# A change to a kernel

A Trainium2 kernel in Tile. Each change is traced through the code before it is run; then its result is given, and at the end why.

## The inputs

From the reference program:

~~~python
D_MODEL = 1024
BATCH = 1
SEQ = 512
DEPTH = 1
DEC_BATCH = 8
DEC_SEQ = 1
PAST_LEN = 4096
PAGE_SIZE = 128
HEAD_DIM = 64
A_HEADS = 8
A_GROUPS = ((128, 1), (512, 4), (2048, 16))
A_WIDTH = A_HEADS * HEAD_DIM
B_HEADS = D_MODEL // HEAD_DIM
B_WIDTH = B_HEADS * HEAD_DIM
DECAY_LORA = 64
AAA_LORA = 64
GATE_LORA = 160
D_FF = -(-8 * D_MODEL // (3 * 256)) * 256
ROPE_THETA = 10000.0
NORM_EPS = 1e-6
GN_EPS = 64e-5
STREAM_BLOCK = 128
A_COLS = len(A_GROUPS) * 3 * A_WIDTH
SHIFT_COLS = 3 * B_WIDTH + DECAY_LORA + AAA_LORA + GATE_LORA
IN_COLS = A_COLS + SHIFT_COLS + 2 * D_MODEL
kernel_name = 'dilated_window_rwkv7_hybrid_step'
~~~

The reference program's inputs, by name, type and shape:

~~~text
x_prompt: float32 [1, 512, 1024]
x_sample: float32 [8, 1, 1024]
cache_kv_g1: float32 [1, 8, 128, 2, 8, 64]
cache_kv_g2: float32 [1, 8, 512, 2, 8, 64]
cache_kv_g3: float32 [1, 8, 2048, 2, 8, 64]
state_shift: float32 [1, 8, 3360]
state_wkv: float32 [1, 8, 16, 64, 64]
norm_mix: float32 [1, 1024]
w_in: float32 [1, 1024, 10016]
mu_shift: float32 [1, 3360]
w0: float32 [1, 1024]
w2: float32 [1, 64, 1024]
a0: float32 [1, 1024]
a2: float32 [1, 64, 1024]
g2: float32 [1, 160, 1024]
k_k: float32 [1, 1024]
k_a: float32 [1, 1024]
r_k: float32 [1, 16, 64]
gn_w: float32 [1, 1024]
gn_b: float32 [1, 1024]
w_proj_a: float32 [1, 512, 1024]
w_proj_b: float32 [1, 1024, 1024]
w_out: float32 [1, 1024, 1024]
norm_ffn: float32 [1, 1024]
w_gate: float32 [1, 1024, 2816]
w_up: float32 [1, 1024, 2816]
w_down: float32 [1, 2816, 1024]
norm_final: float32 [1024]
~~~

## The kernel

This version passes the check below. Parts that the changes do not touch are left out, as marked.

~~~python
from contextlib import ExitStack
import numpy as np
import concourse.bass as bass
import concourse.tile as tile
from concourse import mybir
FP = mybir.dt.float32
FR = mybir.dt.float32r
I32 = mybir.dt.int32
AF = mybir.ActivationFunctionType
ALU = mybir.AluOpType
PSUM = bass.MemoryType.PSUM
DRAM = bass.MemoryType.DRAM
T = 512
NS = 8
NT = T + NS
CH = NT // 2
D = 1024
KD = D // 128
DFF = 2816
KF = DFF // 128
HB = 16
NP = HB // 2
HA = 8
C = 64
NC = T // C
TB = NT // 5
GROUPS = ((128, 1), (512, 4), (2048, 16))
PAST = 4096
RMS_EPS = 1e-6
GN_EPS = 64e-5
KAPPA = 0.5 * float(np.exp(-0.5))
NEG = -1.0e30
SHIFT0 = 4608
WAHEAD = 400
LATER = 4000
GATE0 = 7968
SLACK = 6
RATE = 1.0
def _tile_cols():
    cols = [np.arange(SHIFT0 + 3072, SHIFT0 + 3200), np.arange(SHIFT0 + 3200, SHIFT0 + 3328)]
    for g in range(3):
        for kind in range(3):
            for n in range(4):
                s = g * 1536 + kind * 512 + n * 128
                cols.append(np.arange(s, s + 128))
    for p in range(NP):
        for kind in range(3):
            s = SHIFT0 + kind * 1024 + p * 128
            cols.append(np.arange(s, s + 128))
    for n in range(16):
        s = GATE0 + n * 128
        cols.append(np.arange(s, s + 128))
    return np.stack(cols)
W_LORA, W_XG, W_ATT, W_RKV, W_GATE = 0, 1, 2, 38, 62
def _kt(w, n_out=128):
    k, n = w.shape
    return np.ascontiguousarray(
        w.reshape(k // 128, 128, n // n_out, n_out).transpose(2, 1, 0, 3)
    )
def _feat(v):
    return np.ascontiguousarray(v.reshape(-1, 128).T)
def _constants():
    c = {}
    c["ident"] = np.eye(128, dtype=np.float32)
    p = np.arange(128)
    c["bones"] = (p[:, None] // 64 == p[None, :] // 64).astype(np.float32)
    c["bsel"] = (p[:, None] // 64 == np.arange(2)[None, :]).astype(np.float32)
    s = (p % 64)[:, None]
    t = (p % 64)[None, :]
    strict = (s < t) & (p[None, :] < 64)
    incl = (s <= t) & (p[None, :] >= 64)
    wm = (strict | incl).astype(np.float32)
    c["wmask"] = np.stack([-0.5 * wm, wm], 1).astype(np.float32)
# ... lines 74 to 83 left out
    c["qinit"] = qi
    q = np.arange(128)[:, None]
    k2 = np.arange(256)[None, :]
    dist = q + 128 - k2
    m1 = np.where((dist >= 0) & (dist <= 128), 0.0, NEG)
    k1 = np.arange(128)[None, :]
    m2 = np.where(k1 <= q, 0.0, NEG)
    m3 = np.where((k1 <= q) & ((q - k1) % 4 == 0), 0.0, NEG)
# ... lines 92 to 95 left out
    pos = np.concatenate([np.arange(T), np.full(NS, PAST)]).astype(np.float32)
    ang = (pos[None, :] * freqs[:, None]).astype(np.float32).astype(np.float64)
    cos, sin = np.cos(ang), np.sin(ang)
    c["rope"] = np.stack(
# ... lines 100 to 103 left out
def _layout(x):
# ... lines 105 to 109 left out
    wk = w.reshape(KD, 128, -1)
    cols = _tile_cols()
    a["w_in"] = np.ascontiguousarray(wk[:, :, cols].transpose(2, 1, 0, 3))
    a["w_xg1"] = np.ascontiguousarray(wk[:, :, SHIFT0 + 3328:SHIFT0 + 3360].transpose(1, 0, 2))
    a["w_pa"] = _kt(f["w_proj_a"][0])
# ... lines 115 to 125 left out
    tiles = [np.arange(3072, 3200), np.arange(3200, 3328)]
# ... lines 127 to 154 left out
_OUTS = {
# ... lines 156 to 169 left out
            pr = pr.copy()
            pr[0] = o[0, :, :, :T].reshape(HA, 64, 4, 128).transpose(0, 1, 3, 2).reshape(HA, 64, T)
        keep = min(win, T)
        kvp.append(np.ascontiguousarray(pr[..., T - keep:].transpose(3, 0, 1, 2)).reshape(1, 1, keep, 2, HA, 64))
        kvs.append(np.ascontiguousarray(o[..., T:].transpose(3, 0, 1, 2)).reshape(1, NS, 1, 2, HA, 64))
    sh = r["o_shift"]
    full = np.empty((9, 3360), np.float32)
    tiles = [np.arange(3072, 3200), np.arange(3200, 3328)]
    for p in range(NP):
        for kind in range(3):
            tiles.append(np.arange(kind * 1024 + p * 128, kind * 1024 + p * 128 + 128))
    for n, c in enumerate(tiles):
        full[:, c] = sh[:, n].T
    full[:, 3328:] = sh[:32, 26].T
    wp = r["o_wkvp"].reshape(HB, 64, 64).transpose(0, 2, 1).reshape(1, 1, HB, 64, 64)
    ws = r["o_wkvs"].reshape(2, NP, NS, 64, 64).transpose(2, 1, 0, 3, 4).reshape(1, NS, HB, 64, 64)
    out += kvp
    out += [full[0:1].reshape(1, 1, 3360), wp]
    out += kvs
    out += [full[1:].reshape(1, NS, 3360), ws]
    return tuple(np.ascontiguousarray(o) for o in out)
def _bc(ap, shape):
    return ap.to_broadcast(shape)
def program(tc, I, O, dbg=None):
    nc = tc.nc
    V, S, G, E, SY = nc.vector, nc.scalar, nc.gpsimd, nc.tensor, nc.sync
    XQ = G
    ctx = ExitStack()
    uid = [0]
    def nm(s):
        uid[0] += 1
        return f"{s}_{uid[0]}"
    cp = ctx.enter_context(tc.tile_pool(name="const", bufs=1))
    wp = ctx.enter_context(tc.tile_pool(name="w", bufs=2))
    mmp = ctx.enter_context(tc.tile_pool(name="mm", bufs=4, space=PSUM))
    axp = ctx.enter_context(tc.tile_pool(name="ax", bufs=2, space=PSUM))
    chp = ctx.enter_context(tc.tile_pool(name="ch", bufs=2, space=PSUM))
    drp = ctx.enter_context(tc.tile_pool(name="dr", bufs=1, space=DRAM))
    def const(name, shape, src=None):
        t = cp.tile(shape, FP, name=name)
        G.dma_start(out=t[:], in_=I[src or name])
        return t
    def bank(pool=None, tag="ax"):
        return axp.tile([128, 512], FP, name=nm("ax"), tag="ax")
    def wload(ap, nk, cols=128):
        raw = wp.tile([128, KD, 128], FP, name=nm("raw"), tag="raw")
        hi = wp.tile([128, KD, 128], FR, name=nm("whi"), tag="whi")
        lo = wp.tile([128, KD, 128], FR, name=nm("wlo"), tag="wlo")
        pr = tc.cur_priority
        tc.cur_priority = max(0, pr - WAHEAD)
        SY.dma_start(out=raw[:, :nk, :cols], in_=ap)
        S.copy(out=hi[:, :nk, :cols], in_=raw[:, :nk, :cols])
        V.tensor_tensor(out=lo[:, :nk, :cols], in0=raw[:, :nk, :cols],
                        in1=hi[:, :nk, :cols].bitcast(FP), op=ALU.subtract)
        tc.cur_priority = pr
        return hi, lo
    def gemm_chunk(parts, c, cols=128):
        ps = mmp.tile([128, 512], FP, name=nm("mm"), tag="mm")
        sl = slice(c * CH, c * CH + CH)
        n = len(parts)
        for i, (hi, lo, xh, xl, kw, kx) in enumerate(parts):
            a = hi[:, kw, :cols]
            xa = xh[kx][:, sl] if isinstance(xh, list) else xh[:, kx, sl]
            xb = xl[kx][:, sl] if isinstance(xl, list) else xl[:, kx, sl]
            E.matmul(ps[:cols, :CH], lhsT=a, rhs=xa, start=(i == 0), stop=False)
            E.matmul(ps[:cols, :CH], lhsT=a, rhs=xb, start=False, stop=False)
            E.matmul(ps[:cols, :CH], lhsT=lo[:, kw, :cols], rhs=xa, start=False, stop=(i == n - 1))
        return ps
    def gemm_g(ap, nk, xh, xl, cols=128):
        hi, lo = wload(ap, nk, cols)
        parts = [(hi, lo, xh, xl, k, k) for k in range(nk)]
        out = []
        for c in range(2):
            out.append(gemm_chunk(parts, c, cols))
            yield
        return out
    def run(g):
        try:
            while True:
                next(g)
        except StopIteration as e:
            return e.value
    def gemm(*a):
        return run(gemm_g(*a))
    def woven(main, sides):
        acc = [0.0] * len(sides)
        alive = [True] * len(sides)
        def step(j):
            try:
                next(sides[j][0])
            except StopIteration:
                alive[j] = False
        i = 0
        for _ in main:
            i += 1
            for j, (g, first, rate) in enumerate(sides):
                if alive[j] and i >= first:
                    acc[j] += rate
                    while acc[j] >= 1 and alive[j]:
                        acc[j] -= 1
                        step(j)
# ... lines 271 to 274 left out
    def rsqrt(pool, x, shape, pre):
        y = pool.tile(shape, FP, name=nm("rsy"), tag=pre + "rsy")
        t = pool.tile(shape, FP, name=nm("rst"), tag=pre + "rst")
        V.tensor_scalar(out=y[:].bitcast(I32), in0=x.bitcast(I32), scalar1=-0.5,
                        scalar2=1597463007.0, op0=ALU.mult, op1=ALU.add)
        for _ in range(3):
            V.tensor_tensor(out=t[:], in0=y[:], in1=y[:], op=ALU.mult)
            V.tensor_tensor(out=t[:], in0=t[:], in1=x, op=ALU.mult)
            V.tensor_scalar(out=t[:], in0=t[:], scalar1=-0.5, scalar2=1.5, op0=ALU.mult, op1=ALU.add)
            V.tensor_tensor(out=y[:], in0=y[:], in1=t[:], op=ALU.mult)
        return y
# ... lines 286 to 294 left out
    ones = cp.tile([128, 1], FP, name="ones")
    V.memset(ones[:], 1.0)
    omu = cp.tile([128, 27], FP, name="omu")
    V.tensor_scalar(out=omu[:], in0=mu[:], scalar1=-1.0, scalar2=1.0, op0=ALU.mult, op1=ALU.add)
    half = cp.tile([128, 4, 8], FP, name="half")
    V.tensor_scalar_mul(out=half[:, 0:2], in0=feat[:, F_W0:F_W0 + 2], scalar1=0.5)
    V.tensor_scalar(out=half[:, 2], in0=feat[:, F_KA], scalar1=-0.5, scalar2=1.0, op0=ALU.mult, op1=ALU.add)
    V.tensor_scalar_mul(out=half[:, 3], in0=feat[:, F_KA], scalar1=0.5)
    shout = cp.tile([128, 27, 9], FP, name="shout")
    V.memset(shout[:, 26], 0.0)
    def norm_stats(pool, acc, pre):
        st = bank()
        for b in range(5):
            E.matmul(st[:TB, b:b + 1], lhsT=acc[:, b * TB:(b + 1) * TB], rhs=ones[:], start=True, stop=True)
        v = pool.tile([TB, 5], FP, name=nm("nv"), tag=pre + "nv")
        V.tensor_scalar(out=v[:], in0=st[:TB, :5], scalar1=1.0 / D, scalar2=RMS_EPS, op0=ALU.mult, op1=ALU.add)
        r = rsqrt(pool, v[:], [TB, 5], pre)
        out = []
        for b0, b1 in ((0, 3), (3, 5)):
            pb = bank()
            for b in range(b0, b1):
                E.matmul(pb[:, (b - b0) * TB:(b - b0 + 1) * TB], lhsT=_bc(r[:, b:b + 1], [TB, 128]),
                         rhs=ident[:TB, :TB], start=True, stop=True)
            out.append((b0 * TB, b1 * TB, pb))
        return out
    def sumsq(pool, acc, x, k, pre):
        if k == 0:
            S.activation(out=acc, in_=x, func=AF.Square)
        else:
            q = pool.tile([128, NT], FP, name=nm("sq"), tag=pre + "sq")
            S.activation(out=q[:], in_=x, func=AF.Square)
            V.tensor_tensor(out=acc, in0=acc, in1=q[:], op=ALU.add)
    def split(pool, hi, lo, src, tag=None):
        S.copy(out=hi, in_=src)
        V.tensor_tensor(out=lo, in0=src, in1=hi.bitcast(FP), op=ALU.subtract)
    hctx = ExitStack()
    hp_ = hctx.enter_context(tc.tile_pool(name="h", bufs=1))
    hh = hp_.tile([128, KD, NT], FR, name="hh")
    hl = hp_.tile([128, KD, NT], FR, name="hl")
    with tc.tile_pool(name="n0", bufs=1, reuse_waits="tile") as n0, tc.tile_pool(name="n0b", bufs=2) as n0b:
        xt = n0.tile([128, KD, NT], FP, name="xt")
        for k in range(KD):
            SY.dma_start(out=xt[:, k], in_=I["xT"][:, k])
        acc = n0.tile([128, NT], FP, name="acc0")
# ... lines 339 to 341 left out
        for k in range(KD):
            t = n0b.tile([128, NT], FP, name=nm("hn"), tag="hn")
# ... lines 344 to 347 left out
    def win(n):
        return gemm(I["w_in"][n], KD, hh, hl)
    def win_g(n):
        return gemm_g(I["w_in"][n], KD, hh, hl)
    def evac(out, ps, rows=128):
        for c in range(2):
            S.copy(out=out[:rows, c * CH:(c + 1) * CH], in_=ps[c][:rows, :CH])
    gp_ = hctx.enter_context(tc.tile_pool(name="gate", bufs=2, reuse_waits="tile"))
    ep = hctx.enter_context(tc.tile_pool(name="early", bufs=1, reuse_waits="tile"))
    OAD = drp.tile([128, 4, NT], FP, name="OAD")
    OTD = drp.tile([128, 4, 3, T], FP, name="OTD")
    GTD = drp.tile([128, NP, NT], FP, name="GTD")
    BVD = drp.tile([128, NP, T], FP, name="BVD")
    OBD = drp.tile([128, NP, NT], FP, name="OBD")
    TAD = drp.tile([128, KD, NT], FP, name="TAD")
    GBD = drp.tile([128, KD, NT], FP, name="GBD")
    sp = hctx.enter_context(tc.tile_pool(name="sat", bufs=1, reuse_waits="tile"))
    def full(tag, bufs=1, dt=FP):
        return ep.tile([128, NT], dt, name=nm(tag), tag=tag, bufs=bufs)
    sg = ep.tile([128, 6, NP, NS], FP, name="sg")
    bvs = ep.tile([128, NP, NS], FP, name="bvs")
    gts = ep.tile([128, NP, NS], FP, name="gts")
    def attention():
        st = ExitStack()
        ap = st.enter_context(tc.tile_pool(name="att", bufs=1, reuse_waits="tile"))
        ap2 = st.enter_context(tc.tile_pool(name="att2", bufs=2, reuse_waits="tile"))
        rope = ap.tile([128, 2, NT], FP, name="rope")
        G.dma_start(out=rope[:], in_=I["rope"])
        amask = ap.tile([128, 512], FP, name="amask")
        G.dma_start(out=amask[:], in_=I["amask"])
        stat = sp.tile([128, 3, 2, 4, HA], FP, name="stat")
        late = []
        for g in range(3):
            dil = GROUPS[g][1]
            w0 = W_ATT + g * 12
            Q, K = [], []
            sga = sp.tile([128, 3, 4, NS], FP, name=nm("sga"), tag="sga", bufs=2)
            VT = ap2.tile([128, 4, HA, 64], FP, name=nm("VT"), tag="VT", bufs=2)
            for kind in range(3):
                for n in range(4):
                    ps = win(w0 + kind * 4 + n)
                    raw = ap2.tile([128, NT], FP, name=nm("raw"), tag="raw")
                    evac(raw, ps)
                    if kind < 2:
                        sw = ap2.tile([128, NT], FP, name=nm("sw"), tag="sw")
# ... lines 393 to 397 left out
                        qk = ap2.tile([128, NT], FP, name=nm("qk"), tag=f"qk{kind}", bufs=5)
# ... lines 399 to 401 left out
                            def cl(t):
                                return t[:, :T].rearrange("p (l r) -> p r l", r=4)
# ... lines 404 to 411 left out
                    else:
# ... lines 413 to 416 left out
                        for b in range(4):
                            cols = raw[:, b * 128:b * 128 + 128] if g == 0 else raw[:, b:T:4]
                            E.transpose(pt[:, b * 128:(b + 1) * 128], cols, ident[:])
                        S.copy(out=VT[:, :, 2 * n:2 * n + 2].rearrange("p b h d -> p b (h d)"),
                               in_=pt[:].rearrange("p (b x) -> p b x", b=4))
                    V.tensor_copy(out=sga[:, kind, n], in_=src[:, T:])
            for hp in range(4):
                nb = 7 if g == 0 else 4
                PT = ap2.tile([128, 2, 7, 128], FP, name=nm("PT"), tag="PT", bufs=1)
                for h2 in range(2):
                    h = 2 * hp + h2
                    r0 = h2 * 64
                    q, k = Q[hp][r0:r0 + 64], K[hp][r0:r0 + 64]
                    kw = 256 if g == 0 else 128
                    sm = ap2.tile([128, 4, kw], FP, name=nm("sm"), tag="sm", bufs=2)
                    nmx = ap2.tile([128, 4], FP, name=nm("nmx"), tag="nmx", bufs=4)
                    per = 512 // kw
                    for b0 in range(0, 4, per):
                        ps = bank()
                        for b in range(b0, b0 + per):
                            o = (b - b0) * kw
                            qb = q[:, b * 128:b * 128 + 128]
                            if g:
                                E.matmul(ps[:, o:o + 128], lhsT=qb, rhs=k[:, b * 128:b * 128 + 128], start=True, stop=True)
                                lo, m0 = 0, 256 if g == 1 else 384
                            elif b:
                                E.matmul(ps[:, o:o + 256], lhsT=qb, rhs=k[:, (b - 1) * 128:(b + 1) * 128], start=True, stop=True)
                                lo, m0 = 0, 0
                            else:
                                E.matmul(ps[:, o + 128:o + 256], lhsT=qb, rhs=k[:, 0:128], start=True, stop=True)
                                lo, m0 = 128, 128
                            V.tensor_tensor_reduce(out=sm[:, b, lo:], in0=ps[:, o + lo:o + kw],
                                                   in1=amask[:, m0:m0 + kw - lo], scale=1.0, scalar=-3.0e38,
                                                   op0=ALU.add, op1=ALU.max, accum_out=stat[:, g, 0, b, h:h + 1])
                    V.tensor_scalar_mul(out=nmx[:], in0=stat[:, g, 0, :, h], scalar1=-0.125)
                    for b in range(4):
                        lo = 128 if (g == 0 and b == 0) else 0
                        S.activation(out=sm[:, b, lo:], in_=sm[:, b, lo:], func=AF.Exp, scale=0.125,
                                     bias=nmx[:, b:b + 1], accum_out=stat[:, g, 1, b, h:h + 1])
                    blks = ([(0, 128)] + [(b, o) for b in range(1, 4) for o in (0, 128)]) if g == 0 else \
                        [(b, 0) for b in range(4)]
                    for i0 in range(0, nb, 4):
# ... lines 459 to 463 left out
                        V.tensor_copy(out=PT[:, h2, i0:i0 + m].rearrange("p a b -> p (a b)"), in_=ps[:, :m * 128])
                po = bank()
                for b in range(4):
                    for h2 in range(2):
                        h = 2 * hp + h2
                        o = po[h2 * 64:h2 * 64 + 64, b * 128:(b + 1) * 128]
                        if g == 0 and b:
                            E.matmul(o, lhsT=VT[:, b - 1, h], rhs=PT[:, h2, 2 * b - 1], start=True, stop=False)
                            E.matmul(o, lhsT=VT[:, b, h], rhs=PT[:, h2, 2 * b], start=False, stop=True)
                        else:
                            E.matmul(o, lhsT=VT[:, b, h], rhs=PT[:, h2, b], start=True, stop=True)
                ot = ap2.tile([128, T], FP, name=nm("ot"), tag="ot")
                if g == 0:
                    S.copy(out=ot[:], in_=po[:])
                else:
                    S.copy(out=ot[:].rearrange("p (l r) -> p r l", r=4),
                           in_=po[:].rearrange("p (r l) -> p r l", r=4))
                XQ.dma_start(out=OTD[:, hp, g], in_=ot[:])
            late.append(sample_group(g, sga))
# ... lines 483 to 486 left out
    so = sp.tile([128, 3, 66], FP, name="so")
    first = sp.tile([128, 1], FP, name="first")
    G.dma_start(out=first[:], in_=I["first"])
    def sample_group(g, sga):
        ps = bank()
# ... lines 492 to 494 left out
        sv = sp.tile([128, 3, 64], FP, name=nm("sv"), tag="sv")
# ... lines 496 to 498 left out
        sc = sp.tile([128, 65], FP, name=nm("sc"), tag="sc")
        KR = 8
        for c in range(0, 64, KR):
            kt = sp.tile([128, KR, 64], FP, name=nm("kt"), tag="kt", bufs=2)
# ... lines 503 to 506 left out
        t = sp.tile([128, 64], FP, name=nm("st"), tag="st")
        V.tensor_tensor(out=t[:], in0=sv[:, 1], in1=sv[:, 0], op=ALU.mult)
        V.tensor_reduce(out=sc[:, 64:65], in_=t[:], op=ALU.add, axis=mybir.AxisListType.X)
        V.tensor_reduce(out=so[:, g, 64:65], in_=sc[:], op=ALU.max, axis=mybir.AxisListType.X)
        nmx = sp.tile([128, 1], FP, name=nm("snm"), tag="snm")
        V.tensor_scalar_mul(out=nmx[:], in0=so[:, g, 64:65], scalar1=-0.125)
        S.activation(out=sc[:], in_=sc[:], func=AF.Exp, scale=0.125, bias=nmx[:])
        V.tensor_scalar(out=sc[:, 64:65], in0=sc[:, 64:65], scalar1=first[:], scalar2=None, op0=ALU.mult)
        V.tensor_reduce(out=so[:, g, 65:66], in_=sc[:], op=ALU.add, axis=mybir.AxisListType.X)
        for c in range(0, 64, KR):
            vt = sp.tile([128, KR, 64], FP, name=nm("vt"), tag="kt", bufs=2)
# ... lines 518 to 521 left out
        V.scalar_tensor_tensor(out=so[:, g, 0:64], in0=sv[:, 2], scalar=sc[:, 64:65], in1=so[:, g, 0:64],
                               op0=ALU.mult, op1=ALU.add)
    def sample_merge():
        yield
        e = sp.tile([128, 4], FP, name="sme")
        V.tensor_tensor(out=e[:, 3:4], in0=so[:, 0, 64:65], in1=so[:, 1, 64:65], op=ALU.max)
        V.tensor_tensor(out=e[:, 3:4], in0=e[:, 3:4], in1=so[:, 2, 64:65], op=ALU.max)
        V.tensor_scalar(out=e[:, 0:3], in0=so[:, :, 64], scalar1=e[:, 3:4], scalar2=None, op0=ALU.subtract)
        S.activation(out=e[:, 0:3], in_=e[:, 0:3], func=AF.Exp, scale=0.125)
        V.tensor_scalar(out=so[:, 0], in0=so[:, 0], scalar1=e[:, 0:1], scalar2=None, op0=ALU.mult)
        for g in (1, 2):
            V.scalar_tensor_tensor(out=so[:, 0], in0=so[:, g], scalar=e[:, g:g + 1], in1=so[:, 0],
                                   op0=ALU.mult, op1=ALU.add)
        V.tensor_copy(out=so[:, 0, 64:65], in_=e[:, 3:4])
        s1 = sp.tile([64, 66], FP, name="s1")
        V.tensor_copy(out=s1[:], in_=so[64:128, 0])
        mx = sp.tile([64, 4], FP, name="smx")
        V.tensor_tensor(out=mx[:, 0:1], in0=so[:64, 0, 64:65], in1=s1[:, 64:65], op=ALU.max)
        V.tensor_tensor(out=mx[:, 1:2], in0=so[:64, 0, 64:65], in1=mx[:, 0:1], op=ALU.subtract)
        V.tensor_tensor(out=mx[:, 2:3], in0=s1[:, 64:65], in1=mx[:, 0:1], op=ALU.subtract)
        S.activation(out=mx[:, 1:3], in_=mx[:, 1:3], func=AF.Exp, scale=0.125)
        V.tensor_scalar(out=s1[:], in0=s1[:], scalar1=mx[:, 2:3], scalar2=None, op0=ALU.mult)
        os_ = sp.tile([64, 66], FP, name="os")
        V.scalar_tensor_tensor(out=os_[:], in0=so[:64, 0], scalar=mx[:, 1:2], in1=s1[:], op0=ALU.mult, op1=ALU.add)
        V.reciprocal(out=mx[:, 3:4], in_=os_[:, 65:66])
        V.tensor_scalar(out=os_[:, :64], in0=os_[:, :64], scalar1=mx[:, 3:4], scalar2=None, op0=ALU.mult)
        yield
        ps = bank()
        E.transpose(ps[:64, :64], os_[:, :64], ident[:64, :64])
        oas = sp.tile([128, 32], FP, name="oas")
# ... lines 552 to 555 left out
    def gate_tile(n):
        ps = yield from win_g(W_GATE + n)
        t = gp_.tile([128, NT], FP, name=nm("gt"), tag="g")
        for c in range(2):
            S.activation(out=t[:, c * CH:(c + 1) * CH], in_=ps[c][:, :CH], func=AF.Tanh, scale=0.5)
        return t
    def gate_b(n):
        t = yield from gate_tile(8 + n)
        G.dma_start(out=GBD[:, n], in_=t[:])
    def gates_a():
# ... lines 566 to 571 left out
        for n in range(KD):
            t = yield from gate_tile(n)
            pa = yield from gemm_g(I["w_pa"][n], 4, oa[:4], oa[4:])
            for c in range(2):
                sl = slice(c * CH, (c + 1) * CH)
                V.scalar_tensor_tensor(out=t[:, sl], in0=t[:, sl], scalar=1.0, in1=pa[c][:, :CH], op0=ALU.add, op1=ALU.mult)
            G.dma_start(out=TAD[:, n], in_=t[:])
    def rwkv(late, stat):
        st = ExitStack()
        rp = st.enter_context(tc.tile_pool(name="rw", bufs=1, reuse_waits="tile"))
        r2 = st.enter_context(tc.tile_pool(name="rw2", bufs=2, reuse_waits="tile"))
        Ex = rp.tile([128, NC, C + 1], FP, name="E")
        V.memset(Ex[:, :, 0:1], 1.0)
        QI = []
        for i in range(1):
            q = rp.tile([128, NC, 64], FP, name=f"QI{i}")
            G.dma_start(out=q[:, :, 32:64], in_=I["qinit"])
            QI.append(q)
        def shift(ps, n, tag, rows=128, bufs=1):
            pb = full("pb", 2)
            x = full(tag, bufs)
            for c in range(2):
                sl = slice(c * CH, (c + 1) * CH)
                S.copy(out=pb[:rows, sl], in_=ps[c][:rows, :CH])
                S.activation(out=x[:rows, sl], in_=ps[c][:rows, :CH], func=AF.Copy, scale=omu[:rows, n:n + 1])
            V.scalar_tensor_tensor(out=x[:rows, 1:T], in0=pb[:rows, 0:T - 1], scalar=mu[:rows, n:n + 1],
                                   in1=x[:rows, 1:T], op0=ALU.mult, op1=ALU.add)
# ... lines 599 to 602 left out
        LW = ep.tile([128, NT], FR, name="LW")
        LA = ep.tile([128, NT], FR, name="LA")
        XGh = full("kkn", 1, FR)
        XGl = full("r", 1, FR)
        XS = full("v", 1, FR)
# ... lines 608 to 611 left out
        V.tensor_tensor(out=LW[64:], in0=th[:64], in1=LW[:64].bitcast(FP), op=ALU.subtract)
        S.copy(out=LA[:64], in_=x[64:])
        S.copy(out=LA[64:], in_=x[64:])
        V.tensor_tensor(out=LA[64:], in0=x[64:], in1=LA[64:].bitcast(FP), op=ALU.subtract)
# ... lines 616 to 618 left out
        V.tensor_scalar(out=t[:], in0=t[:], scalar1=0.5, scalar2=0.5, op0=ALU.mult, op1=ALU.add)
# ... lines 620 to 623 left out
        V.tensor_scalar(out=t[:32], in0=t[:32], scalar1=0.5, scalar2=0.5, op0=ALU.mult, op1=ALU.add)
        S.copy(out=XS[0:32], in_=t[:32])
        S.copy(out=XS[64:96], in_=t[:32])
        V.tensor_tensor(out=XS[32:64], in0=t[:32], in1=XS[0:32].bitcast(FP), op=ALU.subtract)
        XQ.dma_start(out=O["o_shift"][:, 0:2], in_=shout[:, 0:2])
        XQ.dma_start(out=O["o_shift"][:, 26], in_=shout[:, 26])
        def lora_w(p):
            raw = ep.tile([128, 2, 128], FP, name=nm("lwr"), tag="lwr", bufs=2)
            SY.dma_start(out=raw[:], in_=I["w_lora"][p, :, 0:2])
            hi = ep.tile([128, 2, 128], FR, name=nm("lwh"), tag="lwh", bufs=1)
            lo = ep.tile([128, 2, 128], FR, name=nm("lwl"), tag="lwl", bufs=1)
            split(r2, hi[:], lo[:], raw[:])
            return hi, lo
        def gate_w(p):
            raw = ep.tile([128, 2, 128], FP, name=nm("lwr"), tag="lwr", bufs=2)
            SY.dma_start(out=raw[:], in_=I["w_lora"][p, :, 2:4])
            hi = ep.tile([128, 2, 128], FR, name=nm("lwh"), tag="lwh", bufs=1)
            lo = ep.tile([128, 2, 128], FR, name=nm("lwl"), tag="lwl", bufs=1)
            st3 = ep.tile([96, 128], FR, name=nm("lws"), tag="lws", bufs=1)
            split(r2, hi[:], lo[:], raw[:])
            S.copy(out=st3[:64], in_=raw[:64, 1])
            S.copy(out=st3[64:96], in_=lo[64:96, 1].bitcast(FP))
            return hi, lo, st3
        def small(prods):
            out = []
            for c in range(2):
                ps = bank()
                sl = slice(c * CH, (c + 1) * CH)
                for i, (w, xx) in enumerate(prods):
                    E.matmul(ps[:, :CH], lhsT=w, rhs=xx[:w.shape[0], sl], start=(i == 0), stop=(i == len(prods) - 1))
                out.append(ps)
            return out
        def prompt(ap):
            return ap[:, :T].rearrange("p (c t) -> p c t", c=NC)
        for p in range(NP):
            hi, lo, st3 = gate_w(p)
            pg = small([(hi[:, 0], XGh), (hi[:, 0], XGl), (lo[:, 0], XGh), (st3[:], XS)])
            t = gp_.tile([128, NT], FP, name=nm("gtt"), tag="g")
# ... lines 662 to 665 left out
        def pair(p):
# ... lines 667 to 672 left out
            for c in range(2):
                S.activation(out=tw[:, c * CH:(c + 1) * CH], in_=zw[c][:, :CH], func=AF.Tanh, scale=0.5,
                             bias=half[:, 0, p:p + 1])
            za = small([(hi[:, 1], LA), (lo[:64, 1], LA)])
            ta = full("ta")
            for c in range(2):
# ... lines 679 to 685 left out
            PC = r2.tile([128, NC], FP, name=nm("PC"), tag="PC", bufs=4)
# ... lines 687 to 693 left out
            for b in range(5):
                E.matmul(ss[:TB, 2 * b:2 * b + 2], lhsT=sq[:, b * TB:(b + 1) * TB], rhs=bsel[:], start=True, stop=True)
            sv = r2.tile([TB, 10], FP, name=nm("kks"), tag="kks")
            V.tensor_scalar_max(out=sv[:], in0=ss[:TB, :10], scalar1=1e-24)
            rn = rsqrt(r2, sv[:], [TB, 10], "kk")
            kkn = full("kkn")
            for b0, b1 in ((0, 3), (3, 5)):
                pb = bank()
                for b in range(b0, b1):
                    for h in range(2):
                        E.matmul(pb[h * 64:h * 64 + 64, (b - b0) * TB:(b - b0 + 1) * TB],
                                 lhsT=_bc(rn[:, 2 * b + h:2 * b + h + 1], [TB, 64]), rhs=ident[:TB, :TB],
                                 start=True, stop=True)
                V.scalar_tensor_tensor(out=kkn[:, b0 * TB:b1 * TB], in0=k[:, b0 * TB:b1 * TB],
                                       scalar=feat[:, F_KK, p:p + 1], in1=pb[:, :(b1 - b0) * TB],
# ... lines 709 to 715 left out
            AR = r2.tile([128, NC, 2, C], FP, name=nm("AR"), tag="AR", bufs=4)
            BK = r2.tile([128, NC, 2, C], FP, name=nm("BK"), tag="BK", bufs=1)
# ... lines 718 to 722 left out
            GB = r2.tile([128, NC, 2 * C], FP, name=nm("GB"), tag="GB", bufs=4)
            GK = r2.tile([128, NC, 2 * C], FP, name=nm("GK"), tag="GK", bufs=4)
            for which, g in ((0, GB), (1, GK)):
                for c0 in range(0, NC, 4):
                    ps = bank()
                    for c in range(c0, c0 + 4):
                        for h in range(2):
                            rs = slice(h * 64, h * 64 + 64)
                            E.matmul(ps[rs, (c - c0) * 128:(c - c0 + 1) * 128], lhsT=BK[rs, c, which],
                                     rhs=AR[rs, c].rearrange("p a t -> p (a t)"), start=True, stop=True)
                    V.tensor_tensor(out=g[:, c0:c0 + 4], in0=ps[:].rearrange("p (c x) -> p c x", c=4),
                                    in1=_bc(wmask[:, which].unsqueeze(1), [128, 4, 128]), op=ALU.mult)
# ... lines 735 to 737 left out
            BT = r2.tile([128, NC, C], FP, name=nm("BT"), tag="BT", bufs=4)
            KT = r2.tile([128, NC, C], FP, name=nm("KT"), tag="KT", bufs=4)
# ... lines 740 to 750 left out
            VT = r2.tile([128, NC, C], FP, name=nm("VTr"), tag="VTr", bufs=4)
# ... lines 752 to 762 left out
            for c in range(2):
                sl = slice(c * CH, (c + 1) * CH)
                ps = bank()
                E.matmul(ps[:, :CH], lhsT=bones[:], rhs=rk[:, sl], start=True, stop=True)
                V.tensor_tensor(out=bv[:, sl], in0=v[:, sl], in1=ps[:, :CH], op=ALU.mult)
            V.tensor_scalar(out=bv[:], in0=bv[:], scalar1=feat[:, F_GNB, p:p + 1], scalar2=None, op0=ALU.add)
            for i, src in ((0, r), (2, k), (3, v), (4, kkn), (5, ta)):
                V.tensor_copy(out=sg[:, i, p], in_=src[:, T:])
# ... lines 771 to 775 left out
        def solve(ps2):
            TD = drp.tile([2, 4, NC, 32, 32], FP, name=nm("TD"))
            TE = drp.tile([2, 4, NC, 32, 32], FP, name=nm("TE"))
# ... lines 779 to 783 left out
            LT = r2.tile([128, 32, 32], FP, name=nm("LT"), tag="LT", bufs=1)
            for a in range(2):
                XQ.dma_start(out=LT[a * 64:a * 64 + 64], in_=TD[:].rearrange("a q c s t -> (a q c) s t"))
            X = r2.tile([128, 16, 32], FP, name=nm("X"), tag="X", bufs=1)
            G.dma_start(out=X[:], in_=I["tinit"])
            for s in range(31):
                m = s // 2 + 1
                w = 31 - s
                t = r2.tile([128, 144], FP, name=nm("xt"), tag="xt", bufs=1)
# ... lines 793 to 801 left out
            for pl, s_ in enumerate(ps2):
                GB = s_["GB"]
# ... lines 804 to 809 left out
            for pl, s_ in enumerate(ps2):
                GB = s_["GB"]
                T1 = r2.tile([128, NC, 32], FP, name=nm("T1"), tag="T1", bufs=1)
                V.transpose(out=T1[:], in_=GB[:, :, 0:32])
                ps = bank()
                for c in range(NC):
                    for h in range(2):
                        r0 = h * 64
                        E.matmul(ps[r0:r0 + 64, c * 32:c * 32 + 32], lhsT=GB[r0:r0 + 32, c, 0:64], rhs=T1[r0:r0 + 32, c],
                                 start=True, stop=True)
                yield
                qi = QI[0]
                V.tensor_copy(out=qi[:, :, 0:32], in_=ps[:, :256].rearrange("p (c x) -> p c x", c=NC))
                ps = bank()
                for c in range(NC):
                    for h in range(2):
                        r0 = h * 64
                        E.matmul(ps[r0:r0 + 64, c * 32:c * 32 + 32], lhsT=qi[r0 + 32:r0 + 64, c],
                                 rhs=GB[r0 + 32:r0 + 64, c, 32:64], start=True, stop=True)
                V.tensor_copy(out=GB[:, :, 32:64], in_=ps[:, :256].rearrange("p (c x) -> p c x", c=NC))
                yield
        def chain(ps2):
            Sp = [None, None]
            Y = [r2.tile([128, NC, C], FP, name=nm("Y"), tag="Y", bufs=2) for _ in ps2]
            W_, U_, Y_, S_ = (slice(j * 64, j * 64 + 64) for j in range(4))
            H = [slice(0, 64), slice(64, 128)]
            for c in range(NC):
                P, U = [], []
                for i, s_ in enumerate(ps2):
                    ps = chp.tile([128, 512], FP, name=nm("ch"), tag="ch")
                    P.append(ps)
                    for h in H:
                        E.matmul(ps[h, W_], lhsT=s_["GK"][h, c, 0:64], rhs=s_["VT"][h, c], start=True, stop=(c == 0))
                    if c:
                        for h in H:
                            E.matmul(ps[h, W_], lhsT=s_["AR"][h, c, 0], rhs=Sp[i][h], start=False, stop=True)
                    w = r2.tile([128, C], FP, name=nm("W"), tag="W", bufs=2)
                    V.tensor_copy(out=w[:], in_=ps[:, W_])
                    U.append(w)
                yield
                for i, s_ in enumerate(ps2):
                    ps, w = P[i], U[i]
                    for h in H:
                        E.matmul(ps[h, U_], lhsT=s_["GB"][h, c, 0:64], rhs=w[h], start=True, stop=True)
                    u = r2.tile([128, C], FP, name=nm("U"), tag="U", bufs=2)
                    V.tensor_copy(out=u[:], in_=ps[:, U_])
                    U[i] = u
                yield
                for i, s_ in enumerate(ps2):
                    ps, u = P[i], U[i]
                    for h in H:
                        E.matmul(ps[h, S_], lhsT=s_["KT"][h, c], rhs=s_["VT"][h, c], start=True, stop=False)
                    for h in H:
                        E.matmul(ps[h, S_], lhsT=s_["BT"][h, c], rhs=u[h], start=False, stop=True)
                    sn = r2.tile([128, C], FP, name=nm("S"), tag="S", bufs=4)
                    if c == 0:
# ... lines 866 to 869 left out
                    for h in H:
                        E.matmul(ps[h, Y_], lhsT=s_["GK"][h, c, 64:128], rhs=s_["VT"][h, c], start=True, stop=False)
                    if c:
                        for h in H:
                            E.matmul(ps[h, Y_], lhsT=s_["AR"][h, c, 1], rhs=Sp[i][h], start=False, stop=False)
                    for h in H:
                        E.matmul(ps[h, Y_], lhsT=s_["GB"][h, c, 64:128], rhs=u[h], start=False, stop=True)
                    S.copy(out=Y[i][:, c], in_=ps[:, Y_])
                    Sp[i] = sn
                yield
            for i, s_ in enumerate(ps2):
# ... lines 881 to 883 left out
                mn = r2.tile([128, NC], FP, name=nm("gm"), tag="gm")
# ... lines 885 to 887 left out
                q = r2.tile([128, NC, C], FP, name=nm("gq"), tag="yf", bufs=1)
                S.activation(out=q[:], in_=y[:], func=AF.Square)
                vr = r2.tile([128, NC], FP, name=nm("gv"), tag="gv")
# ... lines 891 to 899 left out
                bvr = r2.tile([128, T], FP, name=nm("bvr"), tag="yf", bufs=1)
                XQ.dma_start(out=bvr[:], in_=BVD[:, p])
                yf = r2.tile([128, T], FP, name=nm("yf"), tag="Y", bufs=2)
# ... lines 903 to 908 left out
                br = r2.tile([128, T], FP, name=nm("br"), tag="yf", bufs=1)
# ... lines 910 to 912 left out
        def merge():
            ms = [r2.tile([8, 2, T], FP, name=nm("ms"), tag=t, bufs=4) for t in ("AR", "GB", "GK")]
# ... lines 915 to 925 left out
            mm_ = r2.tile([8, T], FP, name=nm("mmx"), tag="BT", bufs=4)
# ... lines 927 to 939 left out
            FD = drp.tile([8, 3, T], FP, name="FD")
# ... lines 941 to 944 left out
            for hp in range(4):
                acc = None
                for g in range(3):
                    oo = r2.tile([128, T], FP, name=nm("oo"), tag="KT", bufs=4)
                    XQ.dma_start(out=oo[:], in_=OTD[:, hp, g])
                    fb = r2.tile([128, T], FP, name=nm("fb"), tag="VTr", bufs=4)
# ... lines 951 to 953 left out
                    if g == 0:
                        acc = r2.tile([128, T], FP, name=nm("oac"), tag="BT", bufs=4)
# ... lines 956 to 961 left out
        def sample_wkv():
            sv = rp.tile([128, 6, 64], FP, name="svr")
# ... lines 964 to 971 left out
            R_, W_, K_, V_, KK_, U_ = range(6)
            ys = rp.tile([128, 64], FP, name="ys")
            for c in range(8):
                sl = slice(c * 8, c * 8 + 8)
                stt = sp.tile([128, 8, 64], FP, name=nm("ss"), tag="kt", bufs=2)
                XQ.dma_start(out=stt[:], in_=I["swkv"][:, sl])
                tm = r2.tile([128, 8, 64], FP, name=nm("sst"), tag="LT", bufs=1)
                sa = r2.tile([128, 8], FP, name=nm("sa"), tag="sa")
                def row(i):
                    return _bc(sv[:, i].unsqueeze(1), [128, 8, 64])
                def col(t):
                    return _bc(t.unsqueeze(2), [128, 8, 64])
# ... lines 984 to 988 left out
                V.tensor_tensor(out=stt[:], in0=stt[:], in1=tm[:], op=ALU.add)
                V.tensor_tensor(out=tm[:], in0=row(K_), in1=col(sv[:, V_, sl]), op=ALU.mult)
                V.tensor_tensor(out=stt[:], in0=stt[:], in1=tm[:], op=ALU.add)
                XQ.dma_start(out=O["o_wkvs"][:, sl], in_=stt[:])
                V.tensor_tensor(out=tm[:], in0=stt[:], in1=row(R_), op=ALU.mult)
                V.tensor_reduce(out=ys[:, sl], in_=tm[:], op=ALU.add, axis=mybir.AxisListType.X)
                yield
            mn = rp.tile([128, 2], FP, name="ysm")
            V.tensor_reduce(out=mn[:, 0:1], in_=ys[:], op=ALU.add, axis=mybir.AxisListType.X)
            V.tensor_scalar_mul(out=mn[:, 0:1], in0=mn[:, 0:1], scalar1=1.0 / 64)
            V.tensor_scalar(out=ys[:], in0=ys[:], scalar1=mn[:, 0:1], scalar2=None, op0=ALU.subtract)
            yq = rp.tile([128, 64], FP, name="ysq")
            V.tensor_tensor(out=yq[:], in0=ys[:], in1=ys[:], op=ALU.mult)
            V.tensor_reduce(out=mn[:, 1:2], in_=yq[:], op=ALU.add, axis=mybir.AxisListType.X)
            V.tensor_scalar(out=mn[:, 1:2], in0=mn[:, 1:2], scalar1=1.0 / 64, scalar2=GN_EPS, op0=ALU.mult, op1=ALU.add)
            rs = rsqrt(rp, mn[:, 1:2], [128, 1], "ys")
            V.tensor_scalar(out=ys[:], in0=ys[:], scalar1=rs[:], scalar2=None, op0=ALU.mult)
            ps = bank()
            E.transpose(ps[:64, :128], ys[:], ident[:])
            yt = rp.tile([128, NP, NS], FP, name="yst")
# ... lines 1009 to 1014 left out
        def seq(*gs):
            for g in gs:
                yield from g
        def group(gi, out, extra):
            for p in (2 * gi, 2 * gi + 1):
                out.append((yield from pair(p)))
            yield from extra
        def back(ps2):
            yield from solve(ps2)
            yield from chain(ps2)
        prev = None
        for gi in range(NP // 2):
            cur = []
            ex = [] if gi == 0 else [gate_b(2 * gi - 2), gate_b(2 * gi - 1)]
            woven(group(gi, cur, seq(*ex)), [(seq(merge(), *late, sample_merge()), 1, 1)] if prev is None else [(back(prev), 1, RATE)])
            prev = cur
        woven(seq(gate_b(6), gate_b(7), gates_a()), [(back(prev), 1, 1), (sample_wkv(), 3, 1)])
        st.close()
    def load_split(pool, src, n, name):
        hi = pool.tile([128, n, NT], FR, name=name + "h")
        lo = pool.tile([128, n, NT], FR, name=name + "l")
        for k in range(n):
            t = pool.tile([128, NT], FP, name=nm(name), tag=name + "t", bufs=2)
            SY.dma_start(out=t[:], in_=src[:, k])
            split(pool, hi[:, k], lo[:, k], t[:])
        return hi, lo
    rwkv(*attention())
    hctx.close()
    with tc.tile_pool(name="x2", bufs=1, reuse_waits="tile") as xp:
        x2 = xp.tile([128, KD, NT], FP, name="x2")
        SY.dma_start(out=x2[:], in_=I["xT"])
        acc = xp.tile([128, NT], FP, name="accf")
        with tc.tile_pool(name="mg", bufs=1, reuse_waits="tile") as gp:
            mh = gp.tile([128, KD, NT], FR, name="mh")
            ml = gp.tile([128, KD, NT], FR, name="ml")
            obh, obl = load_split(gp, OBD, KD, "ob")
            for n in range(KD):
                gb = gp.tile([128, NT], FP, name=nm("gb"), tag="gb", bufs=2)
                ta = gp.tile([128, NT], FP, name=nm("tal"), tag="tal", bufs=2)
# ... lines 1054 to 1056 left out
                for c in range(2):
                    sl = slice(c * CH, (c + 1) * CH)
                    V.scalar_tensor_tensor(out=gb[:, sl], in0=gb[:, sl], scalar=1.0, in1=pb[c][:, :CH], op0=ALU.add, op1=ALU.mult)
                V.tensor_tensor(out=gb[:], in0=gb[:], in1=ta[:], op=ALU.add)
                S.activation(out=mh[:, n], in_=gb[:], func=AF.Copy, scale=0.5)
                V.scalar_tensor_tensor(out=ml[:, n], in0=gb[:], scalar=0.5, in1=mh[:, n].bitcast(FP), op0=ALU.mult, op1=ALU.subtract)
            for n in range(KD):
                po = gemm(I["w_out"][n], KD, mh, ml)
                for c in range(2):
                    sl = slice(c * CH, (c + 1) * CH)
                    V.tensor_tensor(out=x2[:, n, sl], in0=x2[:, n, sl], in1=po[c][:, :CH], op=ALU.add)
                sumsq(gp, acc[:], x2[:, n], n, "f")
        with tc.tile_pool(name="ff", bufs=1, reuse_waits="tile") as fp:
            fh = fp.tile([128, KF, NT], FR, name="fh")
            fl = fp.tile([128, KF, NT], FR, name="fl")
            with tc.tile_pool(name="h2", bufs=1, reuse_waits="tile") as hp2:
                h2h = hp2.tile([128, KD, NT], FR, name="h2h")
                h2l = hp2.tile([128, KD, NT], FR, name="h2l")
                banks = norm_stats(hp2, acc, "f")
                for k in range(KD):
                    t = hp2.tile([128, NT], FP, name=nm("hf"), tag="hf", bufs=2)
                    for a, b, pb in banks:
                        V.scalar_tensor_tensor(out=t[:, a:b], in0=x2[:, k, a:b], scalar=feat[:, F_FFN, k:k + 1],
                                               in1=pb[:, :b - a], op0=ALU.mult, op1=ALU.mult)
                    split(hp2, h2h[:, k], h2l[:, k], t[:])
                for n in range(KF):
                    pg = gemm(I["w_gate"][n], KD, h2h, h2l)
                    pu = gemm(I["w_up"][n], KD, h2h, h2l)
                    for c in range(2):
                        sl = slice(c * CH, (c + 1) * CH)
                        t = hp2.tile([128, CH], FP, name=nm("sl"), tag="sl", bufs=3)
                        S.activation(out=t[:], in_=pg[c][:, :CH], func=AF.Tanh, scale=0.5)
                        V.scalar_tensor_tensor(out=t[:], in0=t[:], scalar=1.0, in1=pg[c][:, :CH], op0=ALU.add, op1=ALU.mult)
                        V.tensor_tensor(out=t[:], in0=t[:], in1=pu[c][:, :CH], op=ALU.mult)
                        S.activation(out=fh[:, n, sl], in_=t[:], func=AF.Copy, scale=0.5)
                        V.scalar_tensor_tensor(out=fl[:, n, sl], in0=t[:], scalar=0.5, in1=fh[:, n, sl].bitcast(FP),
                                               op0=ALU.mult, op1=ALU.subtract)
            with tc.tile_pool(name="fo", bufs=1, reuse_waits="tile") as op:
                for n in range(KD):
                    parts = []
                    for k0 in range(0, KF, 8):
                        nk = min(8, KF - k0)
                        hi, lo = wload(I["w_down"][n][:, k0:k0 + nk], nk)
                        parts += [(hi, lo, fh, fl, k, k0 + k) for k in range(nk)]
                    for c in range(2):
                        sl = slice(c * CH, (c + 1) * CH)
                        po = gemm_chunk(parts, c)
                        V.tensor_tensor(out=x2[:, n, sl], in0=x2[:, n, sl], in1=po[:, :CH], op=ALU.add)
                    sumsq(op, acc[:], x2[:, n], n, "o")
                banks = norm_stats(op, acc, "o")
                for k in range(KD):
                    for a, b, pb in banks:
                        V.scalar_tensor_tensor(out=x2[:, k, a:b], in0=x2[:, k, a:b], scalar=feat[:, F_FIN, k:k + 1],
                                               in1=pb[:, :b - a], op0=ALU.mult, op1=ALU.mult)
                    SY.dma_start(out=O["o_y"][:, k], in_=x2[:, k])
    ctx.close()
def kernel(**inputs):
    import concourse.bacc as _bacc
    import concourse.tile as _tile
    from concourse.bass_utils import run_bass_kernel_spmd as _run
    nc = _bacc.Bacc("TRN2", target_bir_lowering=False, num_devices=1)
    arrays = _layout(inputs)
    ins = {n: nc.dram_tensor(n, a.shape, mybir.dt.from_np(a.dtype), kind="ExternalInput").ap() for n, a in arrays.items()}
    outs = {n: nc.dram_tensor(n, s, FP, kind="ExternalOutput").ap() for n, s in _OUTS.items()}
    with _tile.TileContext(nc) as tc:
        program(tc, ins, outs)
    r = _run(nc, [arrays], core_ids=[0])
    return _assemble(r.results[0])
~~~

## The check

Each version is built for the chip and then run in the instruction-level simulator with its race detector on. The run must end, and the outputs must be finite and agree with the reference within bounds. A version can fail by a data race, a semaphore race, a deadlock, NaN or inf, wrong values, a read of memory that it has not written, or a refusal by the build. The simulator fills memory that was never written with NaN and refuses most reads of bytes that still belong to an earlier tile. Tile gives a tile its slot at its first write; tiles of one tag take their slots in the order in which the code first writes them, while other ready work may be reordered; a deadlock over slots is found when the kernel is built.

## Change 1, to the kernel above

~~~diff
--- before.py
+++ after.py
@@ -194,6 +194,12 @@
     nc = tc.nc
     V, S, G, E, SY = nc.vector, nc.scalar, nc.gpsimd, nc.tensor, nc.sync
     XQ = G
+    class Pinned:
+        def matmul(self, *a, **k):
+            return tc.keep_in_program_order(nc.tensor.matmul(*a, **k))
+        def transpose(self, *a, **k):
+            return tc.keep_in_program_order(nc.tensor.transpose(*a, **k))
+    E = Pinned()
     ctx = ExitStack()
     uid = [0]
     def nm(s):
~~~

### Trace

1. The diff has one hunk.
   - It adds a class `Pinned` in `program`, with `matmul` and `transpose`. Each forwards its arguments to `nc.tensor` and passes the result to `tc.keep_in_program_order`.
   - It rebinds `E = Pinned()`, so every later `E.matmul` and `E.transpose` goes through it.
   - Shapes, banks, tags, operands and written bytes are unchanged. Only the order among TensorE instructions is touched. `V.transpose` is a VectorE call and is not affected.

2. Names: do all printed uses of `E` resolve? Every printed `E.` call is `matmul` or `transpose`. `rwkv` stores its `[128, NC, C + 1]` tile in `Ex`, so `E` is not shadowed. No printed line uses the value that `E.matmul` returns. The left-out lines cannot be inspected for another method. The body of `keep_in_program_order` is not printed; its name is taken at its word, that each pinned instruction follows the previous pinned one in the order of the code.

3. Accumulation groups: can the new order damage one? In `gemm_chunk` the `start` matmul comes first and the `stop` matmul last, with 3 matmuls per part. In `chain`, `W_`, `U_`, `S_` and `Y_` are disjoint columns of one bank, and each group closes before the next opens on its half of the partitions. Code order keeps both shapes, so values are not threatened here.

4. What the pin can remove is freedom needed by slots. A slot is freed only after every accessor of its old tile. If a matmul M1 needs a new tile, and that tile's slot waits on a matmul M2 later in the code, the pin closes a cycle. The question is which tags meet that pattern.

5. Ordinary `gemm_g`: one `wload` takes one `whi` and one `wlo`, of `bufs=2` each. Chunk 0 and chunk 1 read them, and the next `gemm_g` loads afterwards. For load 3 of a sequence, slot 0 needs both chunks of gemm 1, whose matmuls all stand earlier in the code. The FFN loop with `pg` and `pu` holds four `mm` tiles against `bufs=4`; the next `n` waits on VectorE and ScalarE reads that depend on earlier matmuls only. No cycle arises.

6. `small` with `lwh`, `lwl` and `lws` at `bufs=1`: in the gate loop both chunks' matmuls are emitted before the next `gate_w`, so releases lie behind in code order. In `chain`, each `ch` tile finishes within its own trip `c`; two tiles per trip meet `bufs=2`. The next trip's first matmul waits on `S.copy(out=Y[i][:, c], in_=ps[:, Y_])`, fed by earlier matmuls. Parts of `pair` and `solve` are left out and cannot be walked.

7. The `w_down` loop: `for k0 in range(0, KF, 8)` with `KF = 2816 // 128 = 22` gives `k0` = 0, 8, 16 and `nk` = 8, 8, 6. That is three `wload` calls before any `gemm_chunk`. With `wp` at `bufs=2`, call them hi0, hi1, hi2, and likewise for lo. hi2's first write is `S.copy(out=hi[:, :nk, :cols], in_=raw[:, :nk, :cols])`, and it needs hi0's slot at `n = 0` already.

8. Who reads hi0? `parts` has 22 entries, of which entries 0 to 7 use hi0. `gemm_chunk(parts, 0)` reads them in matmuls 0 to 23, hi1 in 24 to 47 and hi2 in 48 to 65. `gemm_chunk(parts, 1)` comes afterwards and reads hi0 again in its own matmuls 0 to 23.

9. Without the pin, the second chunk's hi0 matmuls may run ahead of the first chunk's hi2 matmuls. They write another `mm` tile, and there are four. Once both chunks have used hi0, slot 0 is free and hi2 is filled. So the unchanged kernel has a way through.

10. With the pin, chunk 0 matmul 48 needs hi2. hi2 needs hi0 released. hi0 needs chunk 1 matmuls 0 to 23. Those are pinned behind chunk 0 matmul 48, so the cycle is closed. Could the lowered priority from `WAHEAD` help? No: priority chooses among ready work, and hi2's copy is not ready. Could a different slot serve? hi1 is likewise read by chunk 1 matmuls 24 to 47. Every schedule is caught, at `n = 0`.

11. Other places: `norm_stats` and attention's `bank()` use two `ax` slots, whose VectorE or ScalarE readers in the printed code depend on earlier matmuls. The `load_split` tiles are read by VectorE and ScalarE only. No race is suggested, because the edit only adds ordering.

12. Weighing: the slot cycle in the `w_down` loop is certain from the printed lines. It concerns allocation, which is resolved while the kernel is built, before any value is computed. A refusal of the wrapper call itself is less likely. The forecast is a deadlock over the `whi`/`wlo` slots.

Verdict before the run: it deadlocks (chance of passing: 4 in 100).

### Result

The version deadlocked.

~~~text
DeadlockException: Deadlock detected!
Tile whi_2182_15230 (needed by I-15233, InstTensorCopy from kernel.py::227) is waiting for a slot of tag 'whi' of pool 'w' (bufs=2); all of that tag's slots are held by whi_2176_15218, whi_2179_15224.
Tile raw_2189_15378 (needed by I-15381, InstDMACopy from kernel.py::226) is waiting for a slot of tag 'raw' of pool 'w' (bufs=2); all of that tag's slots are held by raw_2181_15229, raw_2186_15372.
If the tiles on a line above must be live at the same time, raise bufs= for their tag or give some of them another tag.
  line 1127, in kernel: with _tile.TileContext(nc) as tc:
~~~

## Trying a fix

Step 10 found this cycle. At n = 0, whi_2182 is hi2 and its I-15233 is the copy; the holders whi_2176 and whi_2179 are hi0 and hi1. raw_2181 feeds hi2; raw_2186 and raw_2189 belong to n = 1. Both chunks must finish each block before the next load.

~~~diff
--- before.py
+++ after.py
@@ -230,6 +230,7 @@
         tc.cur_priority = pr
         return hi, lo
-    def gemm_chunk(parts, c, cols=128):
-        ps = mmp.tile([128, 512], FP, name=nm("mm"), tag="mm")
+    def gemm_chunk(parts, c, cols=128, ps=None, head=True, tail=True):
+        if ps is None:
+            ps = mmp.tile([128, 512], FP, name=nm("mm"), tag="mm")
         sl = slice(c * CH, c * CH + CH)
         n = len(parts)
@@ -238,7 +239,7 @@
             xa = xh[kx][:, sl] if isinstance(xh, list) else xh[:, kx, sl]
             xb = xl[kx][:, sl] if isinstance(xl, list) else xl[:, kx, sl]
-            E.matmul(ps[:cols, :CH], lhsT=a, rhs=xa, start=(i == 0), stop=False)
+            E.matmul(ps[:cols, :CH], lhsT=a, rhs=xa, start=(head and i == 0), stop=False)
             E.matmul(ps[:cols, :CH], lhsT=a, rhs=xb, start=False, stop=False)
-            E.matmul(ps[:cols, :CH], lhsT=lo[:, kw, :cols], rhs=xa, start=False, stop=(i == n - 1))
+            E.matmul(ps[:cols, :CH], lhsT=lo[:, kw, :cols], rhs=xa, start=False, stop=(tail and i == n - 1))
         return ps
     def gemm_g(ap, nk, xh, xl, cols=128):
@@ -1100,13 +1101,14 @@
             with tc.tile_pool(name="fo", bufs=1, reuse_waits="tile") as op:
                 for n in range(KD):
-                    parts = []
+                    po = [None, None]
                     for k0 in range(0, KF, 8):
                         nk = min(8, KF - k0)
                         hi, lo = wload(I["w_down"][n][:, k0:k0 + nk], nk)
-                        parts += [(hi, lo, fh, fl, k, k0 + k) for k in range(nk)]
+                        parts = [(hi, lo, fh, fl, k, k0 + k) for k in range(nk)]
+                        for c in range(2):
+                            po[c] = gemm_chunk(parts, c, ps=po[c], head=(k0 == 0), tail=(k0 + nk == KF))
                     for c in range(2):
                         sl = slice(c * CH, (c + 1) * CH)
-                        po = gemm_chunk(parts, c)
-                        V.tensor_tensor(out=x2[:, n, sl], in0=x2[:, n, sl], in1=po[:, :CH], op=ALU.add)
+                        V.tensor_tensor(out=x2[:, n, sl], in0=x2[:, n, sl], in1=po[c][:, :CH], op=ALU.add)
                     sumsq(op, acc[:], x2[:, n], n, "o")
                 banks = norm_stats(op, acc, "o")
~~~

hi0 and lo0 are released by 24 matmuls of chunk 0 and 24 of chunk 1, all ahead of the first matmul that reads hi2, so the pinned order now agrees with the two slots. No SBUF is added. Two mm banks are open together against bufs=4, each with one start and one stop and the same order of sums. The message names no earlier wait; what remains after this loop is one norm_stats, whose ax tiles free in order. A fault past the build is the remaining risk. Chance of passing: 91 in 100.

The patched version passed the check.

The run confirms in the simulator, not on a chip, that the patch cures the slot cycle with the pin kept whole. "Both chunks must finish each block before the next load" is too strong: only block 0 had to be finished by both, before the first matmul that reads hi2. Given up is part of an overlap: of chunk 1's matmuls of the same `n`, chunk 0's addition to `x2` now has only the last 18 beside it. In the unchanged kernel it could have at most 42 of them, because hi2 waits for chunk 1's 24 matmuls of a block before chunk 0 can end. No other printed loop loads more weight sets than `bufs` before its matmuls.

## Why change 1 failed

The deciding rule is that a new tile of a tag whose slots are all held takes a slot only when every reader of one of the holding tiles is done; the message shows both slots held. Before the change nothing held chunk 1 behind chunk 0's matmul 48, so chunk 1 could finish with the first tile. In the patched loop the two open groups have separate banks, so neither `start` clears the other's bits, by the Trainium skill's PSUM page.

On a chip. The build stops while the instructions are being ordered, so no program exists and nothing reaches a chip.

The trace in hindsight. The forecast was right. Steps 7 to 10 decided it, and their counts hold: 22 parts, 66 matmuls per chunk, third tile from matmul 48.

Step 11 says "The `load_split` tiles are read by VectorE and ScalarE only". That is true of the staging tile `t`; the lines that use `obh` and `obl` are left out, so it rested on unseen code. Step 6 left `pair` and `solve` open. The patched version keeps the pin and does not touch those parts, and it passed, so they do build under the pin. Step 2 took `keep_in_program_order` by its name, and the deadlock bears that out.

To carry over. When matmuls are pinned to code order, find for each new weight tile the older tiles that hold all of its tag's slots under `bufs`. For at least one of them, every matmul that reads it must stand in the code before the first matmul that reads the new one.
